# A change to a kernel

A Trainium2 kernel in raw Bass. Each change is traced through the code before it is run; then its result is given, and at the end why.

## The inputs

From the reference program:

~~~python
D_MODEL = 1024
BATCH = 1
SEQ = 512
DEPTH = 2
ATT_HEADS = 8
ATT_KV_HEADS = 2
HEAD_DIM = 64
IDX_HEADS = 8
IDX_DIM = 64
TOPK_MAX = 256
Q_BLOCK = 128
ROPE_THETA = 10000.0
RWKV_HEADS = 4
RWKV_HEAD = 64
RWKV_DECAY_LORA = 32
RWKV_A_LORA = 32
RWKV_MV_LORA = 32
RWKV_GATE_LORA = 64
RWKV_GN_EPS = 64e-5
GDN_HEADS = 4
GDN_HEAD = 64
GDN_CONV = 4
GDN_CHUNK = 64
D_FF = 2816
NORM_EPS = 1e-6
ATT_W = ATT_HEADS * HEAD_DIM
KV_W = ATT_KV_HEADS * HEAD_DIM
RWKV_W = RWKV_HEADS * RWKV_HEAD
GDN_W = GDN_HEADS * GDN_HEAD
MIX_W = ATT_W + RWKV_W + GDN_W
ATT_SPLITS = (ATT_W, KV_W, KV_W, IDX_HEADS * IDX_DIM, IDX_DIM, IDX_HEADS)
RWKV_SPLITS = (RWKV_W, RWKV_W, RWKV_W, RWKV_DECAY_LORA, RWKV_A_LORA, RWKV_GATE_LORA)
GDN_SPLITS = (GDN_W, GDN_W, GDN_W, GDN_W, GDN_HEADS, GDN_HEADS)
RWKV_IN = sum(RWKV_SPLITS)
GROUP_SPLITS = (sum(ATT_SPLITS), RWKV_IN, sum(GDN_SPLITS))
IN_W = sum(GROUP_SPLITS)
DEPTH_2 = 1
MEM_LEN = 256
EPS = 1e-6
FOX_HEADS = 8
FOX_HEAD_DIM = 64
TOP_K = 2
def setup_inputs(seed=0):
    out = dict(first_inputs(seed))
    for name, value in second_inputs(seed + 1).items():
        if name != "x":
            out[name + "_2"] = value
    return out
def setup_inputs(seed=0):
    import zlib
    import numpy as np
    out = dict(_drawn_inputs(seed))
    spreads = {}
    factors = {'att_q_norm': 7.054,
     'att_k_norm': 7.094,
     'rwkv_a0': 3.278,
     'rwkv_gn_w': 5.221,
     'rwkv_gn_b': 4.617,
     'rwkv_v0': 8.0,
     'rwkv_v_down': 7.445,
     'rwkv_v_up': 5.538,
     'gdn_o_norm': 4.659,
     'mem_norm_2': 8.0,
     'mix_norm_2': 4.607,
     'b_forget_2': 3.298,
     'w_alpha_up_2': 2.831,
     'b_alpha_2': 6.7,
     'fox_out_gain_2': 7.544,
     'gla_out_gain_2': 8.0,
     'cross_norm_2': 8.0,
     'moe_norm_2': 4.241,
     'b_router_group_2': 6.172,
     'b_router_expert_2': 28.024,
     'final_norm_2': 8.051}
    for name, (base, spread) in spreads.items():
        noise = np.random.default_rng([zlib.crc32(name.encode()), seed]).standard_normal(out[name].shape)
        drawn = base * np.exp(spread * noise) if base else spread * noise
        out[name] = jnp.asarray(drawn.astype(out[name].dtype))
    for name, factor in factors.items():
        out[name] = (out[name] * factor).astype(out[name].dtype)
    return out
~~~

## The kernel

This version passes the check below. Parts that the changes do not touch are left out, as marked.

~~~python
from contextlib import ExitStack
import concourse.bass as bass
from concourse import mybir
F32 = mybir.dt.float32
F32R = mybir.dt.float32r
U32 = mybir.dt.uint32
I32 = mybir.dt.int32
ALU = mybir.AluOpType
ACT = mybir.ActivationFunctionType
AX = mybir.AxisListType.X
P = 128
DEPTH, D, SEQ, D_FF = 2, 1024, 512, 2816
# ... lines 13 to 22 left out
N_EXPERTS = 16
MORE = 7
BLOCKS = N_EXPERTS + MORE
# ... lines 26 to 28 left out
HD = 64
TOPK = 128
ARENA = 28000
# ... lines 32 to 44 stand in the diff
    "f4 g f2 g f3 g f g f2 p g f3 g f3 g f3 g2 p f3 g2 f g f g f3 g f13 g f2 g f2 p f3 g f g2 f g2 f2 "
    "g3")
CROSS_AT = ARENA - 2 * 4 * MEM
NEG = -1e30
def _columns(widths):
    out, at = {}, 0
    for name, w in widths:
        out[name] = (at, w)
        at += w
    return out, at
# ... lines 55 to 61 stand in the diff
    ("dt_bias", 4), ("o_norm", 2), ("lora_up", 256), ("v_down", 64), ("v_up", 256)])
PAR2, NPAR2 = _columns([
    ("mem_norm", KC), ("mix_norm", KC), ("cross_norm", KC), ("moe_norm", KC), ("final_norm", KC), ("b_forget", 1),
# ... lines 65 to 69 left out
    def step(self, *names):
        self.count += 1
        for name in names:
            assert name not in self.found, name
            self.found[name] = self.count
        return self.sem, 1
    def at(self, *name):
        return self.sem, 1 if self.value is None else self.value[name]
# ... lines 78 to 81 left out
class Silent:
    def wait_ge(self, *a, **k):
        return self
    then_inc = dma_start = matmul = transpose = activation = tensor_tensor = tensor_scalar = wait_ge
    scalar_tensor_tensor = tensor_reduce = reciprocal = memset = tensor_copy = max = match_replace = wait_ge
    tensor_tensor_scan = tensor_tensor_reduce = copy_predicated = indirect_dma_start = wait_ge
def in_turns(turns, strands):
    for turn in turns.split():
# ... lines 90 to 104 left out
def sweep(ap, n):
    return ap.unsqueeze(1).to_broadcast([P, n, ap.shape[-1]])
# ... lines 107 to 112 left out
def heads4(ap):
    return ap.rearrange("p (h t) -> p h t", h=4)
# ... lines 115 to 118 left out
def build(nc, x_in, mem_in, const_in, w1_in, w2_in, y_out):
    with ExitStack() as ctx:
        def sb(name, n):
            return ctx.enter_context(nc.sbuf_tensor(name, [P, n], F32))
        def semaphore(name):
            return ctx.enter_context(nc.semaphore(name))
        pe, act, dve, pool = (Done(semaphore(n)) for n in (
            "matmuls_done", "activations_done", "vectors_done", "pool_done"))
        landed = [semaphore(f"slot{n}_landed") for n in range(RING)]
        par_landed = semaphore("parameters_landed")
        const_landed, mem_landed, y_stored, x_saved, x_back = (
            semaphore(n) for n in ("const_landed", "mem_landed", "y_stored", "x_saved", "x_back"))
        x_landed = [semaphore(f"x_half{n}_landed") for n in range(2)]
        expert_landed = [semaphore(f"expert_slot{n}_landed") for n in range(E_RING)]
        rows_zeroed, rows_scattered = semaphore("rows_zeroed"), semaphore("rows_scattered")
# ... lines 134 to 139 stand in the diff
        xT = sb("xT", KC * SEQ)[:, :].rearrange("p (c t) -> p c t", c=KC)
        xn_at = -(-nc.sbuf_base // 32) * 32
        xn = sb("xn", KC * SEQ)[:, :].rearrange("p (c t) -> p c t", c=KC)
# ... lines 143 to 169 left out
        def C(name, n=None):
            a, w = CONST[name]
            return const[:, a:a + w] if n is None else const[:, a + n * P:a + (n + 1) * P]
# ... lines 173 to 186 left out
        ident, ones, bones = C("ident"), C("ones"), C("bones")
# ... lines 188 to 206 left out
        for at, n, who in ((0, 17, pe), (17, 4, dve), (21, 2, dve), (23, 2, dve), (25, 1, pe)):
# ... lines 208 to 213 left out
        def sync_program(e):
            for k, source in enumerate(sources):
# ... lines 216 to 231 left out
                for l in range(DEPTH):
                    if k == IN_AT[l] + RING:
# ... lines 234 to 239 stand in the diff
                    if k == OUT_AT[l] + RING:
                        e.wait_ge(*pe.at("state", l, NT - 1, 1))
# ... lines 242 to 279 left out
        def square_act(e, tag, i, wait):
            c = norm_order[tag][i]
            if wait is not None:
                e.wait_ge(*wait)
# ... lines 284 to 312 left out
        def norm_pe(e, tag, before=None):
# ... lines 314 to 324 left out
        def norm_dve(e, tag, gains, rows=None):
# ... lines 326 to 331 left out
        def x_hi_act(e, key, gains, c, ready):
            for wait in ready:
                e.wait_ge(*wait)
# ... lines 335 to 474 left out
        def ffn_steps(key):
            for part, pairs in enumerate(FFN_PARTS):
                k, kd = part_slots(key, part)
                for i in range(3 * pairs):
                    gate = i // 2 if i < 2 * pairs and i % 2 else None
                    up = i // 2 - 1 if i and i <= 2 * pairs and i % 2 == 0 else None
# ... lines 481 to 522 left out
        def out_start_pe(e, k, order, ready):
            e.wait_ge(*dve.at("slot", k))
            for i, d in enumerate(order):
                for wait in ready.get(i, []):
                    e.wait_ge(*wait)
# ... lines 528 to 538 left out
        def out_act(e, tag, k, count, more, done, ahead=0, begun=0):
            for n in range(ahead, 1):
                for wait in done[0]:
                    e.wait_ge(*wait)
                split_act(e, k + n)
            for c in range(begun, 2 * count):
                for wait in done.get(c, []):
                    e.wait_ge(*wait)
# ... lines 547 to 551 left out
        def out_dve(e, tag, k, count, more, order, ahead=0, key=None, gains=None, ready=None, begun=0):
# ... lines 553 to 560 left out
            if ready is not None:
                e.wait_ge(*ready)
# ... lines 563 to 597 left out
        def own(e, done):
            e.wait_ge(*done.last())
# ... lines 600 to 604 left out
        def unit_act(e, tag, x, scale, eps_col, wrk, ready):
            for c in range(2):
                for wait in ready:
                    e.wait_ge(*wait)
# ... lines 609 to 616 left out
        def unit_pe(e, tag, wrk, banks, free):
            b_unit[tag] = banks
            yield
            for wait in free:
                e.wait_ge(*wait)
# ... lines 622 to 637 left out
        def heads_pe(e, tag, wrk, stat, b, free):
            yield
            for wait in free:
                e.wait_ge(*wait)
# ... lines 642 to 657 left out
        def heads_act(e, tag, x, scale, eps_col, wrk, stat, b, ready):
            for wait in ready:
                e.wait_ge(*wait)
# ... lines 661 to 668 left out
        def heads_dve(e, tag, x, factor, stat, b):
# ... lines 670 to 672 left out
            yield
            for c in range(2):
                e.wait_ge(*pe.at("head_spread", tag, c))
# ... lines 676 to 689 stand in the diff
                    made.then_inc(*pe.step(("LT", tag, lv, q)))
                    yield
                for i in range(2):
                    q = 2 * part + i
                    e.wait_ge(*act.at("stage", tag, lv, q))
                    for h in range(4):
                        left, right = R.Tt[:, q, h, :], R.W[i][:, h * P:(h + 1) * P]
                        made = e.matmul(B[i][:, h * P:(h + 1) * P], *((left, right) if lv < 6 else (right, left)),
                                        start=True, stop=True)
# ... lines 699 to 713 stand in the diff
                    e.activation(R.W[i], B[i][:, :], ACT.Copy).then_inc(*act.step(("stage", tag, lv, q)))
                    yield
# ... lines 716 to 728 stand in the diff
                    q = 2 * part + i
                    dst, mask = (R.T[:, i], "lev") if lv < 6 else (R.Tt[:, q], "levT")
                    e.wait_ge(*pe.at("TLT", tag, lv, q))
                    e.copy_predicated(dst, sweep(C(mask, lv), 4).bitcast(U32), heads4(B[i][:, :])).then_inc(
                        *dve.step(("T", tag, lv, q)))
                    yield
# ... lines 735 to 747 stand in the diff
        P_LAST = P_ATT + 9
        def rows_room(key, tag, at, rows, first, high):
            N = Room()
            N.key, N.tag, N.at = key, tag, at
            N.rows = [mixed[:, c, :] for c in rows[0]] + [arena[:, a:a + SEQ] for a in rows[1]]
            N.low = [x_lo[:, c, :] for c in rows[0]] + [arena_r(f"rest{key}_{a}", a, SEQ) for a in rows[1]]
            N.first, N.high = arena_r(f"first{key}", first, SLOT), high
            return N
        def high_of(N, n):
            return N.first if n == 1 else N.high[n % 2]
        def layer_rows(l, S, D_):
            at = S.turned_at
            return rows_room(l, ("mix", l), IN_AT[l], (range(4), (at + 2 * SLOT, at + 2 * SLOT + SEQ, S.late_at,
                             S.late_at + SEQ)), D_.qk_at, [arena_r(f"high{l}_{n}", at + n * SLOT, SLOT) for n in range(2)])
# ... lines 762 to 818 left out
        def rows_high_act(e, N):
            for c in norm_order[N.tag]:
                e.wait_ge(*dve.at("normed", N.tag, c))
                e.activation(x_hi[:, c, :], N.rows[c], ACT.Copy).then_inc(*act.step(("rows_high", N.key, c)))
        def rows_low_dve(e, N):
            for i, c in enumerate(norm_order[N.tag]):
                e.wait_ge(*act.at("rows_high", N.key, c))
                e.wait_ge(*pe.at("rows_used", N.key, c))
                e.tensor_tensor(N.low[c], N.rows[c], x_hi[:, c, :].bitcast(F32), ALU.subtract).then_inc(
                    *dve.step(*([("rows_low", N.key)] if i == KC - 1 else [])))
        def projections_act(e, l, R, D_, S, N):
# ... lines 830 to 850 left out
            for n in range(4):
                split_in_act(e, N, 5 + n)
                for c in range(2):
                    i = P_QKVZ + 2 * n + c
                    b = from_bank(i)
                    if n == 3:
                        e.activation(D_.z_[:, c, :], b[:, :], ACT.Silu).then_inc(*act.step(("in", l, i)))
                    else:
                        if n:
                            e.wait_ge(*dve.at("conv", l, n - 1, c))
                        e.activation(D_.raw[c], b[:, :], ACT.Copy).then_inc(*act.step(("in", l, i)))
                    yield
            for n, dst in enumerate((0, 256, 512, 640, 896)):
                if n < 4:
                    split_in_act(e, N, 9 + n)
                for m in range(2):
# ... lines 867 to 872 left out
                    else:
                        e.activation(S.tok[:, ts, dst:dst + 256], b, ACT.Copy).then_inc(*act.step(("in", l, i)))
# ... lines 875 to 882 left out
        def rwkv_room(l, A, S):
# ... lines 884 to 903 left out
            R.AK, R.RB, R.RK = (heads4(S.late[:, n * 512:(n + 1) * 512]) for n in range(3))
# ... lines 905 to 908 left out
        def pair(b):
            return b[:, 0:2 * P].rearrange("p (h t) -> p h t", h=2)
        def scores(e, lhs, rhs, q, b):
            for half in range(2):
                for c in range(2):
                    part = half_of(half)
                    made = e.matmul(b[half][:, c * P:(c + 1) * P], lhs[part, cols_of(c, q)], rhs[part, cols_of(c, q)],
                                    start=True, stop=True)
            return made
        def masked(e, dst, b, mask, *name):
# ... lines 919 to 928 stand in the diff
            l, B, W = R.l, R.B, R.W
            tag = ("rwkv", l)
            yield
            up = par1("lora_up")
            e.wait_ge(*act.at("lora_gate", l))
            for c in range(2):
                for n, (lo, hi) in enumerate(LORA):
                    if 3 * c + n >= 2:
                        e.wait_ge(*act.at("lora", l, 3 * c + n - 2))
                    e.matmul(B[(3 * c + n) % 2][:, :], up[lo:hi, c * P:(c + 1) * P], R.lora[lo:hi, :], start=True,
                             stop=True).then_inc(*pe.step(("up", l, 3 * c + n)))
# ... lines 940 to 950 left out
            if l:
                e.wait_ge(*act.at("low", l))
# ... lines 953 to 962 left out
            for c in range(2):
                e.wait_ge(*dve.at("rk", l, c))
                e.matmul(B[c][:, :], bones, W[c], start=True, stop=True).then_inc(*pe.step(("bonus", l, c)))
                yield
            for n, src in enumerate((flat(R.v_), R.Bt, R.Kt)):
                for c in range(2):
# ... lines 969 to 972 left out
                    for t in range(NT):
                        made = e.transpose(B[c][:, t * P:(t + 1) * P], src[:, cols_of(c, t)], ident)
                    made.then_inc(*pe.step(("turn", l, n, c)))
                    yield
            for part in range(2):
# ... lines 978 to 992 stand in the diff
                yield from inverse_pe(e, tag, R, B, part)
            for q in range(NT):
                for n, (lhs, rhs) in enumerate(((R.Kt, R.At), (R.Bt, R.Rt), (R.Kt, R.Rt))):
                    if n:
                        e.wait_ge(*dve.at(("AK", "RB")[n - 1], l, q))
                    else:
                        e.wait_ge(*(dve.at("state_raw", l, q - 1) if q else dve.at("T", tag, 6, NT - 1)))
                    scores(e, lhs, rhs, q, B).then_inc(*pe.step((("AK", "RB", "RK")[n], l, q)))
# ... lines 1001 to 1003 left out
                for half, c in HEADS:
                    part = half_of(half)
                    e.matmul(B[half][:, c * HD:(c + 1) * HD], R.At[part, cols_of(c, q)], R.scaled[part, c, :],
# ... lines 1007 to 1053 left out
        def rwkv_act(e, R):
            l, B, W = R.l, R.B, R.W
# ... lines 1056 to 1060 left out
            for c in range(2):
                for n, (dst, bias) in enumerate(((R.ld, "w0"), (R.a_, "a0"), (R.g_, None))):
                    b = B[(3 * c + n) % 2]
                    e.wait_ge(*pe.at("up", l, 3 * c + n))
                    if bias:
                        e.activation(dst[:, c, :], b[:, :], ACT.Sigmoid, bias=par1(bias)[:, c:c + 1]).then_inc(
                            *act.step(("lora", l, 3 * c + n)))
                    else:
                        e.activation(dst[:, c, :], b[:, :], ACT.Copy).then_inc(*act.step(("lora", l, 3 * c + n)))
# ... lines 1070 to 1072 left out
            if l:
                e.wait_ge(*pe.at("v_down", l))
                e.activation(W[1][0:32, :], B[0][0:32, :], ACT.Copy).then_inc(*act.step(("low", l)))
            yield
            if l:
                e.wait_ge(*pe.at("v_up", l, 1))
                for c in range(2):
                    e.activation(W[c], B[c][:, :], ACT.Sigmoid, bias=par1("v0")[:, c:c + 1]).then_inc(
# ... lines 1081 to 1096 left out
            for n, dst in enumerate((R.v_tok, R.b_tok, R.k_tok)):
                for c in range(2):
                    e.wait_ge(*pe.at("turn", l, n, c))
                    if n == 0 and c == 0:
                        e.wait_ge(*dve.at("r_read", l))
                    e.activation(dst[:, :, c * P:(c + 1) * P], B[c][:, :].rearrange("p (t n) -> p t n", t=NT),
                                 ACT.Copy).then_inc(*act.step(("tok", l, n, c)))
                    yield
# ... lines 1105 to 1113 stand in the diff
                    yield
                yield from inverse_act(e, tag, R, B, part)
            for q in range(NT):
# ... lines 1117 to 1125 left out
            yield from heads_act(e, ("gn", l), R.y, 1.0 / HD, 2, W, R.stat, B, [dve.at("centred", l, 1)])
            yield
        def rwkv_dve(e, R):
            l, B, W = R.l, R.B, R.W
            tag = ("rwkv", l)
# ... lines 1131 to 1153 left out
            else:
                e.tensor_tensor(df, vf, R.v_, ALU.subtract).then_inc(*dve.step())
                own(e, dve)
                for c in range(2):
                    e.wait_ge(*act.at("v_gate", l, c))
                    e.tensor_tensor(df[:, c, :], df[:, c, :], W[c], ALU.mult).then_inc(*dve.step())
# ... lines 1160 to 1164 left out
            for c in range(2):
                own(e, dve)
                e.tensor_scalar(W[c], R.a_[:, c, :], -1.0, par1("k_a")[:, c:c + 1], ALU.add, ALU.mult).then_inc(
# ... lines 1168 to 1189 left out
            for c in range(2):
                e.scalar_tensor_tensor(out=W[c], in0=R.r_[:, c, :], scalar=par1("r_k")[:, c:c + 1], in1=R.k_[:, c, :],
# ... lines 1192 to 1204 left out
            e.tensor_tensor(R.e_pos, rf, R.e_pos, ALU.mult).then_inc(*dve.step(("r_read", l)))
            for n in range(3):
                for c in range(2):
# ... lines 1208 to 1223 stand in the diff
                    e.wait_ge(*pe.at(("AK", "RB", "RK")[n], l, q))
                    if q == 0:
                        e.wait_ge(*pe.at("rotated", l, NT - 1, 2))
                    masked(e, dst, B, C(mask), ("AK", "RB", "RK")[n], l, q)
# ... lines 1228 to 1295 left out
        def delta_pe(e, R):
            l, B, W = R.l, R.B, R.W
# ... lines 1298 to 1324 left out
            for part in range(2):
                for i in range(2):
# ... lines 1327 to 1329 left out
                    elif part:
                        e.wait_ge(*dve.at("T", tag, 6, 1))
# ... lines 1332 to 1349 left out
                    e.wait_ge(*dve.at("low", l, q))
                    for h in range(4):
                        made = e.transpose(R.D4[:, h * P:(h + 1) * P], R.low[:, h, :], ident)
                    made.then_inc(*pe.step(("Lt", l, q)))
# ... lines 1354 to 1360 left out
            for c in range(2):
                e.wait_ge(*dve.at("T", tag, 6, NT - 1))
# ... lines 1363 to 1414 left out
        def delta_act(e, R):
            l, B, W = R.l, R.B, R.W
            tag = ("delta", l)
            for n, dst in enumerate((R.q_, R.k_, R.v_)):
                for c in range(2):
                    e.wait_ge(*dve.at("conv", l, n, c))
                    e.activation(dst[:, c, :], dst[:, c, :], ACT.Silu).then_inc(*act.step(("conv_out", l, n, c)))
# ... lines 1422 to 1450 left out
            for part in range(2):
                for i in range(2):
# ... lines 1453 to 1458 left out
                    if q == 0:
                        e.wait_ge(*pe.at("in", l, P_LAST))
                    for n in range(2):
                        e.wait_ge(*pe.at(("Lt", "Xt")[n], l, q))
                        e.activation((R.Lt[:, i], R.Xt[:, q])[n], heads4((R.D4, B[0])[n][:, :]), ACT.Copy).then_inc(
# ... lines 1464 to 1466 left out
            for c in range(2):
                e.wait_ge(*pe.at("q_decay", l, c))
                e.activation(W[c], B[c][:, :], ACT.Exp).then_inc(*act.step(("q_decay", l, c)))
# ... lines 1470 to 1485 left out
        def delta_dve(e, R):
            l, B, W = R.l, R.B, R.W
            tag = ("delta", l)
            cw = par1("conv")
            for n, dst in enumerate((R.q_, R.k_, R.v_)):
                for c in range(2):
                    at = 4 * (2 * n + c)
                    e.wait_ge(*act.at("in", l, P_QKVZ + 2 * n + c))
                    e.tensor_scalar(dst[:, c, :], R.raw[c], cw[:, at + 3:at + 4], None, ALU.mult).then_inc(*dve.step())
# ... lines 1495 to 1502 left out
            e.tensor_tensor(R.g, R.small[:, :, 12:16], sweep(par1("dt_bias"), NT), ALU.add).then_inc(*dve.step())
# ... lines 1504 to 1539 left out
            for part in range(2):
                for i in range(2):
                    q = 2 * part + i
                    e.wait_ge(*pe.at("decay", l, q))
                    if i or part:
                        e.wait_ge(*pe.at("Lt", l, q - 1))
                    own(e, dve)
                    e.tensor_tensor(R.dec, heads4(R.D4[:, :]), wide(R.gcum[:, q, :], [P, 4, P]), ALU.subtract).then_inc(
# ... lines 1548 to 1552 left out
                    e.tensor_tensor(R.dec, R.dec, sweep(C("lower"), 4), ALU.mult).then_inc(*dve.step())
                    own(e, dve)
                    for n, dst in enumerate((R.low, R.att)):
                        e.wait_ge(*pe.at(("kk", "qk")[n], l, q))
                        if n:
                            e.wait_ge(*(pe.at("Xt", l, q - 1) if q else pe.at("in", l, P_LAST)))
                        for half in range(2):
                            e.tensor_tensor(dst[:, 2 * half:2 * half + 2, :], pair(B[half]),
                                            R.dec[:, 2 * half:2 * half + 2, :], ALU.mult).then_inc(
                                *dve.step(*([(("low_raw", "att")[n], l, q)] if half else [])))
                        if n == 0:
                            own(e, dve)
# ... lines 1565 to 1579 stand in the diff
                yield
            e.wait_ge(*pe.at("rotated", l, NT - 1, 2))
            e.memset(R.state, 0.0).then_inc(*dve.step(("state0", l)))
# ... lines 1583 to 1658 left out
        def attention_pe(e, M, blocks, first, ready):
            tag, n = M.tag, len(blocks)
            for wait in ready:
                e.wait_ge(*wait)
            for i in range(n + 2):
                if i < n:
                    g, b = first + i, blocks[i]
                    if g:
                        e.wait_ge(*(act if b.mask is None else dve).at("read", tag, g - 1))
                    for m, (left, right) in enumerate(b.products):
                        made = e.matmul(M.SCORES[:, :b.width], left, right, start=m == 0, stop=m == len(b.products) - 1)
                    made.then_inc(*pe.step(("scores", tag, g)))
                yield
                if 1 <= i <= n:
# ... lines 1673 to 1678 left out
                    made.then_inc(*pe.step(("turn", tag, g)))
# ... lines 1680 to 1690 left out
        def attention_dve(e, M, blocks, first, scale):
            tag, n = M.tag, len(blocks)
            for i in range(n + 2):
# ... lines 1694 to 1702 left out
                if i < n:
                    g, b = first + i, blocks[i]
                    mx, nm, sm, iv = stats(M, g)
                    e.wait_ge(*pe.at("scores", tag, g))
                    if b.mask is None:
                        e.tensor_reduce(mx, M.SCORES[:, :b.width], AX, ALU.max).then_inc(*dve.step())
                    else:
                        if g >= 2:
                            e.wait_ge(*pe.at("turn", tag, g - 2))
# ... lines 1712 to 1754 left out
        def dsa_blocks(S, q):
            w, blocks = P * (q + 1), []
# ... lines 1757 to 1801 left out
        def dsa_act(e, S):
# ... lines 1803 to 1848 left out
            e.wait_ge(*pe.at("TLT", ("delta", l), 6, NT - 1))
# ... lines 1850 to 1852 left out
        def dsa_pool(e, S):
            l = S.l
            for t in range(NT):
# ... lines 1856 to 1858 left out
                if t == 0:
                    e.wait_ge(*act.at("in", l, P_LAST))
                if t >= 2:
                    e.wait_ge(*dve.at("rotated", l, t - 2))
                e.tensor_tensor(w3[:, :, 0:32], S.heads[:, t, :, 32:64], sweep(sin[:, 0:32], 20), ALU.mult).then_inc(
                    *pool.step())
                e.tensor_tensor(w3[:, :, 32:64], S.heads[:, t, :, 0:32], sweep(sin[:, 32:64], 20), ALU.mult).then_inc(
# ... lines 1866 to 1869 left out
        def dsa_dve(e, S):
# ... lines 1871 to 1886 left out
            for t in range(NT):
# ... lines 1888 to 1890 left out
                else:
                    e.wait_ge(*act.at("keys", l, NT - 1))
                    e.wait_ge(*act.at("in", l, P_LAST))
                e.tensor_tensor(S.o3, S.heads[:, t], sweep(S.rope[:, t, 0:HD], 20), ALU.mult).then_inc(*dve.step())
# ... lines 1895 to 1902 left out
            for q in range(NT):
                w = P * (q + 1)
                mask = C("cmask")[:, 4 * P - w:4 * P]
                keep, score, spare = S.keeps[q % 2][:, 0:w], S.score[:, :w], S.spare[:, :w]
                if q > 0:
# ... lines 1908 to 1919 left out
                    e.tensor_tensor(score, score, mask, ALU.add).then_inc(*dve.step())
# ... lines 1921 to 1933 left out
                    e.tensor_reduce(S.need, keep, AX, ALU.add).then_inc(*dve.step())
# ... lines 1935 to 1939 left out
                    e.tensor_tensor_scan(spare, ones[:, 0:1].to_broadcast([P, w]), score, 0.0, ALU.mult,
# ... lines 1941 to 1948 left out
                else:
                    e.tensor_copy(keep, mask).then_inc(*dve.step(("keep", l, q)))
                own(e, dve)
                yield
                yield from attention_dve(e, S.attend, dsa_blocks(S, q), 8 * q, HD ** -0.5)
            split_dve(e, OUT_AT[l])
            for n in range(2):
                yield
# ... lines 1957 to 1969 stand in the diff
            F.q_, F.k_ = (A.take(4 * SEQ).rearrange("p (c t) -> p c t", c=4) for _ in range(2))
            F.v = A.take(NT * 512).rearrange("p (t n) -> p t n", t=NT)
# ... lines 1972 to 1994 left out
        def second_pe(e, F, N):
# ... lines 1996 to 2004 left out
            for i, c in enumerate(order):
                e.wait_ge(*dve.at("normed", "mix2", c))
                e.matmul(out[0:48, :], w[:, c, 0:48], N.rows[c], start=i == 0, stop=i == KC - 1).then_inc(
# ... lines 2008 to 2044 left out
        def second_act(e, F, G, N):
# ... lines 2046 to 2057 left out
            for n, (dst, scale) in enumerate(((G.q_, HD ** -0.5), (G.k_, 1.0))):
                for c in range(2):
                    i = Q_GLA + 2 * n + c
                    e.activation(dst[:, c * SEQ:(c + 1) * SEQ], from_bank(i)[:, :], ACT.Copy, scale=scale).then_inc(
# ... lines 2062 to 2097 left out
        def tile_unit_pe(e, tag, q, wrk, heads, sums, stat, b, free):
            for wait in free:
                e.wait_ge(*wait)
# ... lines 2101 to 2119 left out
        def tile_unit_act(e, tag, q, x, wrk, heads, sums, stat, ready):
            for wait in ready:
# ... lines 2122 to 2147 left out
        def fox_blocks(F):
            blocks = []
# ... lines 2150 to 2316 left out
        def gla_dve(e, G):
# ... lines 2318 to 2343 left out
            for q in range(NT):
                for half in range(2):
                    dst, src = pair_of(q, half)
                    e.wait_ge(*pe.at("pair", -1, q, half))
                    e.tensor_tensor(dst, src, sweep(ident, 2), ALU.mult).then_inc(*dve.step(("pair", -1, q, half)))
# ... lines 2349 to 2352 left out
            for lv in range(7):
# ... lines 2354 to 2371 left out
                mask = sweep(C("levT", lv), 2).bitcast(U32)
                for q in range(NT):
                    for half in range(2):
                        dst, src = pair_of(q, half)
# ... lines 2376 to 2440 left out
        def cross_room(F):
            X, A = Room(), Arena(4 * SLOT)
# ... lines 2443 to 2448 left out
        def cross_blocks(X, n):
            blocks = []
# ... lines 2451 to 2618 left out
            e.tensor_tensor(base, base, C("expert"), ALU.subtract).then_inc(*dve.step())
# ... lines 2620 to 2628 left out
            e.scalar_tensor_tensor(out=place, in0=sweep(C("expert"), NT), scalar=float(P), in1=place, op0=ALU.mult,
                                   op1=ALU.add).then_inc(*dve.step())
# ... lines 2631 to 2636 left out
            e.tensor_copy(ids_row, col[:, 264:272]).then_inc(*dve.step(("rows",)))
# ... lines 2638 to 2645 left out
            e.tensor_tensor(seven, sweep(ends, MORE), wide(C("expert")[:, 0:MORE], [P, MORE, 16]), ALU.is_le).then_inc(
                *dve.step())
# ... lines 2648 to 2860 left out
        def experts_sync(e):
            def rows(b):
# ... lines 2863 to 2951 left out
        R, D_, S, N = [], [], [], []
# ... lines 2953 to 2962 left out
        X = cross_room(F)
# ... lines 2964 to 3066 left out
        block = ctx.enter_context(nc.Block())
# ... lines 3068 to 3082 left out
def layout(inputs):
# ... lines 3084 to 3093 left out
        out, at = [], 0
# ... lines 3095 to 3112 left out
    def first_parameters(l):
        lora = np.concatenate([f("rwkv_w_up")[l], f("rwkv_a_up")[l], f("rwkv_g_up")[l]], 0)
        up = np.zeros((P, 256), np.float32)
# ... lines 3116 to 3170 left out
    gate, up = (f(n)[0].reshape(N_EXPERTS, 4, 2, P, 512) for n in ("w_expert_gate_2", "w_expert_up_2"))
    both = np.stack([gate, up], 4).transpose(0, 1, 3, 2, 4, 5).reshape(N_EXPERTS, 4, P, SLOT)
    down = f("w_expert_down_2")[0].reshape(N_EXPERTS, 2, 2, P, D).transpose(0, 1, 3, 2, 4).reshape(N_EXPERTS, 2, P, SLOT)
    slots2 += list(np.concatenate([both, down], 1).reshape(6 * N_EXPERTS, P, SLOT))
    r, s = np.arange(P)[:, None], np.arange(P)[None, :]
    lev = [((r >> (n + 1)) == (s >> (n + 1))) & ((r >> n) % 2 == 1) & ((s >> n) % 2 == 0) for n in range(7)]
    half = HD // 2
    inv = np.float32(10000.0) ** (-np.arange(half, dtype=np.float32) / np.float32(half))
    ang = np.arange(SEQ, dtype=np.float32)[:, None] * inv[None, :]
    cos, sin = np.cos(ang), np.sin(ang)
    rope = np.concatenate([cos, cos, -sin, sin], 1).reshape(NT, P, 2 * P // 2).transpose(1, 0, 2).reshape(P, -1)
# ... lines 3182 to 3188 stand in the diff
            "slots_1": np.stack(slots1), "slots_2": np.stack(slots2)}
def kernel(**inputs):
    import numpy as np
    import concourse.bacc as bacc
    from concourse.bass_utils import run_bass_kernel_spmd
    arrays = layout(inputs)
    nc = bacc.Bacc("TRN2", target_bir_lowering=False, num_devices=1)
    ins = [nc.dram_tensor(n, a.shape, F32, kind="ExternalInput").ap() for n, a in arrays.items()]
    out = nc.dram_tensor("y_t", (P, KC, SEQ), F32, kind="ExternalOutput").ap()
    build(nc, *ins, out)
    r = run_bass_kernel_spmd(nc, [arrays], core_ids=[0])
    y = np.asarray(r.results[0]["y_t"])
    return np.ascontiguousarray(y.transpose(2, 1, 0).reshape(1, SEQ, D))
~~~

## The check

Each version is built for the chip and then run in the instruction-level simulator with its race detector on. The run must end, and the outputs must be finite and agree with the reference within bounds. A version can fail by a data race, a semaphore race, a deadlock, NaN or inf, wrong values, a read of memory that it has not written, or a refusal by the build. The simulator fills memory that was never written with NaN and refuses most reads of bytes that still belong to an earlier tile.

## Change 1, to the kernel above

~~~diff
--- before.py
+++ after.py
@@ -32,13 +32,13 @@
 RWKV_ROOM = 11272
 TURNS = (
     "p2 r p r2 p r2 p r5 p r2 p r p3 r d p3 d p r d p d2 r2 d p r d p r p2 r2 p r4 p2 r2 s p r d s5 "
-    "p3 s2 r2 d r3 s r d2 r s4 r d s4 r d2 s3 r s r3 d s3 r2 s4 r s r s3 r s3 d s15 d r s2 d s d s10 "
-    "r s r2 s r d s r2 s r s3 r3 s r s r3 s r2 s4 r d r2 s2 r2 s r2 s3 r s d s3 d s3 r s3 r s d s2 r "
-    "d s3 r s3 d r s3 d r2 s3 r s2 r d s2 d s2 r2 s2 r2 s2 r2 d s d r d2 r s2 r s d2 r d s r d2 r s d "
-    "r2 d r s3 d r d r d s r d s r d r d s2 r2 d s r s d2 r d2 r s d s r d2 r d2 r d2 s2 r d s2 d r d "
-    "s3 r d s3 d s3 d s r s2 d s3 d r d s3 d r s3 d r s r d s r s3 d s2 d r s2 d r s3 d2 s r s d s d "
-    "r d4 s d s r d s r s d3 s d r d s d3 s2 d3 s d s d s d r d2 r d3 s d s2 r d2 r2 s d3 s r d s r d "
-    "s2 r d r s3 d r s3 d r s d s2 d r s d r s2 r s r d s2 d s3 d r s3 d r d s2 d s r d2 s3 d s d2")
+    "p3 s2 r2 d r3 s d2 r s4 d s4 r d2 s4 r d s3 r s5 r s6 d s15 d s2 d s d s10 r s r2 s r d s r2 s "
+    "r s3 r3 s r s r3 s r2 s4 r d r2 s2 r2 s r2 s3 r s d s3 d s6 r s d s2 d s3 r s3 d s3 d r s5 d "
+    "s2 d s2 r s2 r s2 r s r d r s2 r s d r s r d r s r2 d r s3 d r d r d s r d s r d r d s2 r2 d s "
+    "r s d2 r d2 r s d s r d2 r d2 r d2 s2 r d s2 d r d s3 r d s3 d s3 d s r s2 d s3 d r d s3 d r "
+    "s3 d r s r d s r s3 d s2 r s2 r s3 d s r s2 d r d s d s r d s r s d3 s d r d s d3 s2 d3 s d s "
+    "d s d r d2 r d3 s d s2 r d2 r2 s d3 s r d s r d s2 r d r s3 d r s3 d r s d s2 d r s d r s2 r s "
+    "r d s2 d s3 d r s3 d r d s2 d s r d2 s3 d s d2")
 TURNS_2 = (
     "p6 g p g p3 g2 p g f g p g p g p g p g2 p2 g f3 g f g f g f m4 g f m2 g m2 f3 g f3 g f3 g f3 g p "
     "g f9 m p f2 g2 f g f g f p g f3 g f3 g f3 g2 f3 m p m g f3 g f3 p f3 p g f2 p g f m p g f2 p g "
@@ -55,7 +55,8 @@
 CONST, NCONST = _columns([
     ("ident", P), ("ones", P), ("bones", P), ("rope", NT * 2 * HD), ("cmask", 4 * P), ("upper", P), ("lower", P),
     ("slower", P), ("supper", P), ("lev", 7 * P), ("levT", 7 * P), ("rank4", 4),
-    ("expert", N_EXPERTS)])
+    ("expert", N_EXPERTS), ("block", P)])
+BASE = 8
 PAR1, NPAR1 = _columns([
     ("ffn_norm0", KC), ("ffn_norm1", KC), ("mix_norm", KC), ("qk_norm", 10 * HD), ("mu", 7), ("w0", 2), ("a0", 2),
     ("k_k", 2), ("k_a", 2), ("r_k", 2), ("gn_w", 2), ("gn_b", 2), ("v0", 2), ("conv", 24), ("a_log", 4),
@@ -134,6 +135,9 @@
         rows_landed, rows_stored = ([semaphore(f"rows{n}_{what}") for n in range(2)] for what in ("landed", "stored"))
         rows_back = [semaphore(f"rows_of_tile{n}_back") for n in range(NT)]
         x_rows, y_rows = (nc.dram_tensor(n, (BLOCKS * P, D), F32).ap() for n in ("x_rows", "y_rows"))
+        base_moved = {who: semaphore(f"{who}_base_moved") for who in ("rwkv", "delta")}
+        base_in, base_out = ({who: nc.dram_tensor(f"{who}_base_{what}", (8, P, BASE), F32).ap() for who in base_moved}
+                             for what in ("in", "out"))
         x_aside = nc.dram_tensor("x_aside", (P, KC, SEQ), F32).ap()
         bank = [ctx.enter_context(nc.psum_tensor(f"bank{n}", [P, 512], F32)) for n in range(8)]
         x_at = -(-nc.sbuf_base // 32) * 32
@@ -234,6 +238,9 @@
                         e.wait_ge(*dve.at("normed", ("mix", l), norm_order["mix", l][-1]))
                         e.dma_start(x_aside, xT).then_inc(x_saved, 16)
                     if k == OUT_AT[l]:
+                        for who, room in (("rwkv", R[l]), ("delta", D_[l])):
+                            for part in range(2):
+                                base_sync(e, (who, l), room, part)
                         e.wait_ge(*pe.at("TLT", ("delta", l), 6, NT - 1))
                     if k == OUT_AT[l] + 1:
                         e.wait_ge(*pe.at("scores", ("dsa", l), 8 * NT - 1))
@@ -676,14 +683,83 @@
                 e.scalar_tensor_tensor(out=x[:, c, :], in0=x[:, c, :], scalar=factor, in1=b[c][:, :], op0=ALU.mult,
                                        op1=ALU.mult).then_inc(*dve.step(("unit", tag, c)))
             yield
+        def moved(tag, part, n):
+            return base_moved[tag[0]], 16 * (4 * (2 * tag[1] + part) + n)
+        def base_sync(e, tag, R, part):
+            blocks, solved, rows = base_homes(R)[:3]
+            who = tag[0]
+            e.wait_ge(*dve.at("diagonal", tag, part))
+            e.dma_start(base_in[who].rearrange("m p j -> p m j"), rows.rearrange("p (m j) -> p m j", j=BASE)).then_inc(
+                base_moved[who], 16)
+            e.wait_ge(*moved(tag, part, 1))
+            e.dma_start(blocks, base_in[who].rearrange("m (b j) i -> (m b) (j i)", j=BASE)).then_inc(base_moved[who], 16)
+            e.wait_ge(*dve.at("solved", tag, part))
+            e.dma_start(base_out[who].rearrange("m (b i) c -> (m b) (i c)", i=BASE), solved).then_inc(
+                base_moved[who], 16)
+            e.wait_ge(*moved(tag, part, 3))
+            e.dma_start(rows.rearrange("p (m c) -> p m c", c=BASE), base_out[who].rearrange("m p c -> p m c")).then_inc(
+                base_moved[who], 16)
+        def base_homes(R):
+            n = BASE * BASE
+            return [R.W[1][:, m * n:(m + 1) * n] for m in (0, 1, 2, 3)]
+        def base_dve(e, tag, R, part, high):
+            blocks, solved, rows, products = base_homes(R)
+            matrices = [x.rearrange("p q h t -> p (q h) t") for x in (R.T, R.Lt)]
+            e.wait_ge(*act.at(high, tag[1], 2 * part + 1))
+            e.tensor_tensor(matrices[0], matrices[1], sweep(C("block"), 8), ALU.mult).then_inc(*dve.step())
+            e.memset(solved, 0.0).then_inc(*dve.step())
+            own(e, dve)
+            for m in range(8):
+                e.tensor_reduce(rows[:, m * BASE:(m + 1) * BASE],
+                                matrices[0][:, m, :].rearrange("p (b j) -> p j b", j=BASE), AX, ALU.add).then_inc(
+                    *dve.step(*([("diagonal", tag, part)] if m == 7 else [])))
+            e.memset(solved[:, 0:BASE * BASE:BASE + 1], 1.0).then_inc(*dve.step())
+            yield
+            at = blocks.rearrange("p (j i) -> p j i", i=BASE)
+            out = solved.rearrange("p (i c) -> p i c", c=BASE)
+            e.wait_ge(*moved(tag, part, 2))
+            own(e, dve)
+            e.tensor_copy(solved[:, BASE:BASE + 1], blocks[:, 1:2]).then_inc(*dve.step())
+            for i in range(2, BASE):
+                own(e, dve)
+                terms = products[:, 0:i * i].rearrange("p (c j) -> p c j", j=i)
+                e.tensor_tensor(terms, out[:, 0:i, 0:i].rearrange("p j c -> p c j"), sweep(at[:, 0:i, i], i),
+                                ALU.mult).then_inc(*dve.step())
+                own(e, dve)
+                e.tensor_reduce(out[:, i, 0:i], terms, AX, ALU.add).then_inc(
+                    *dve.step(*([("solved", tag, part)] if i == BASE - 1 else [])))
+            yield
+            e.wait_ge(*moved(tag, part, 4))
+            shape = [P, 4, P // BASE, BASE]
+            kept = C("block").rearrange("p (b j) -> p b j", j=BASE).unsqueeze(1).to_broadcast(shape)
+            for i in range(2):
+                own_rows = rows.rearrange("p (m c) -> p m c", c=BASE)[:, 4 * i:4 * i + 4, :]
+                e.tensor_tensor(R.T[:, i].rearrange("p h (b j) -> p h b j", j=BASE),
+                                own_rows.unsqueeze(2).to_broadcast(shape), kept, ALU.mult).then_inc(
+                    *dve.step(("T", tag, 2, 2 * part + i)))
+            yield
+        def turn_pe(e, tag, R, B, part, lv):
+            for i in range(2):
+                q = 2 * part + i
+                e.wait_ge(*dve.at("T", tag, lv, q))
+                for h in range(4):
+                    made = e.transpose(B[i][:, h * P:(h + 1) * P], R.T[:, i, h, :], ident)
+                made.then_inc(*pe.step(("turn", tag, lv, q)))
+                yield
+        def turn_act(e, tag, R, B, part, lv):
+            for i in range(2):
+                q = 2 * part + i
+                e.wait_ge(*pe.at("turn", tag, lv, q))
+                e.activation(R.Tt[:, q], heads4(B[i][:, :]), ACT.Copy).then_inc(*act.step(("Tt", tag, lv, q)))
+                yield
         def inverse_pe(e, tag, R, B, part):
-            for lv in range(1, 7):
+            for n in range(3):
+                yield
+            yield from turn_pe(e, tag, R, B, part, 2)
+            for lv in range(3, 7):
                 for i in range(2):
                     q = 2 * part + i
-                    if lv > 1:
-                        e.wait_ge(*act.at("Tt", tag, lv - 1, q))
-                    else:
-                        e.wait_ge(*dve.at("start", tag, q))
+                    e.wait_ge(*act.at("Tt", tag, lv - 1, q))
                     for h in range(4):
                         made = e.matmul(B[i][:, h * P:(h + 1) * P], R.Lt[:, i, h, :], R.T[:, i, h, :], start=True,
                                         stop=True)
@@ -699,15 +775,12 @@
                     made.then_inc(*pe.step(("TLT", tag, lv, q)))
                     yield
                 if lv < 6:
-                    for i in range(2):
-                        q = 2 * part + i
-                        e.wait_ge(*dve.at("T", tag, lv, q))
-                        for h in range(4):
-                            made = e.transpose(B[i][:, h * P:(h + 1) * P], R.T[:, i, h, :], ident)
-                        made.then_inc(*pe.step(("turn", tag, lv, q)))
-                        yield
+                    yield from turn_pe(e, tag, R, B, part, lv)
         def inverse_act(e, tag, R, B, part):
-            for lv in range(1, 7):
+            for n in range(3):
+                yield
+            yield from turn_act(e, tag, R, B, part, 2)
+            for lv in range(3, 7):
                 for i in range(2):
                     q = 2 * part + i
                     e.wait_ge(*pe.at("LT", tag, lv, q))
@@ -716,13 +789,12 @@
                 yield
                 yield
                 if lv < 6:
-                    for i in range(2):
-                        q = 2 * part + i
-                        e.wait_ge(*pe.at("turn", tag, lv, q))
-                        e.activation(R.Tt[:, q], heads4(B[i][:, :]), ACT.Copy).then_inc(*act.step(("Tt", tag, lv, q)))
-                        yield
-        def inverse_dve(e, tag, R, B, part):
-            for lv in range(1, 7):
+                    yield from turn_act(e, tag, R, B, part, lv)
+        def inverse_dve(e, tag, R, B, part, high):
+            yield from base_dve(e, tag, R, part, high)
+            yield
+            yield
+            for lv in range(3, 7):
                 yield
                 yield
                 for i in range(2):
@@ -735,13 +807,6 @@
                 if lv < 6:
                     yield
                     yield
-        def identities_pool(e, tag, R, part, ready):
-            for wait in ready:
-                e.wait_ge(*wait)
-            for i in range(2):
-                e.tensor_copy(R.T[:, i], sweep(ident, 4)).then_inc(*pool.step())
-                e.tensor_copy(R.Tt[:, 2 * part + i], sweep(ident, 4)).then_inc(
-                    *pool.step(*([("identities", tag, part)] if i else [])))
         P_LORA, P_SMALL, P_RKV, P_QKVZ, P_ATT = 0, 1, 2, 8, 16
         SPLIT_SLOTS = [(1 + n, P_RKV + 2 * n) for n in range(3)] + [(4 + n, P_QKVZ + 2 * n) for n in range(4)] + [
             (8 + n, P_ATT + 2 * n) for n in range(5)]
@@ -919,10 +984,6 @@
             for half in range(2):
                 e.tensor_tensor(dst[:, 2 * half:2 * half + 2, :], pair(b[half]), sweep(mask, 2), ALU.mult).then_inc(
                     *dve.step(*([name] if half else [])))
-        def first_level(e, dst, b, mask, *name):
-            for half in range(2):
-                e.copy_predicated(dst[:, 2 * half:2 * half + 2, :], sweep(mask, 2).bitcast(U32), pair(b[half])).then_inc(
-                    *dve.step(*([name] if half else [])))
         LORA = ((0, 32), (32, 64), (64, 128))
         HEADS = [(half, c) for c in range(2) for half in range(2)]
         def rwkv_pe(e, R):
@@ -978,15 +1039,11 @@
                 for i in range(2):
                     q = 2 * part + i
                     if i:
-                        e.wait_ge(*dve.at("start", tag, q - 1))
                         e.wait_ge(*act.at("rLt", l, q - 1))
                     elif part:
                         e.wait_ge(*dve.at("T", tag, 6, 1))
                     else:
                         e.wait_ge(*act.at("tok", l, 2, 1))
-                    scores(e, R.At, R.Bt, q, B).then_inc(*pe.step(("AB", l, q)))
-                    yield
-                    e.wait_ge(*dve.at("T0", l, q))
                     scores(e, R.Bt, R.At, q, B).then_inc(*pe.step(("BA", l, q)))
                     yield
                 e.wait_ge(*act.at("rLt", l, 2 * part + 1))
@@ -1105,9 +1162,7 @@
             for part in range(2):
                 for i in range(2):
                     q = 2 * part + i
-                    yield
                     e.wait_ge(*pe.at("BA", l, q))
-                    e.wait_ge(*dve.at("start", tag, q))
                     for half in range(2):
                         e.activation(R.Lt[:, i, 2 * half:2 * half + 2, :], pair(B[half]), ACT.Copy).then_inc(
                             *act.step(*([("rLt", l, q)] if half else [])))
@@ -1208,16 +1263,8 @@
                     yield
             for part in range(2):
                 for i in range(2):
-                    q = 2 * part + i
-                    e.wait_ge(*pe.at("AB", l, q))
-                    if i == 0:
-                        e.wait_ge(*pool.at("identities", tag, part))
-                    first_level(e, R.T[:, i], B, C("lev", 0), "T0", l, q)
-                    yield
-                    e.wait_ge(*pe.at("BA", l, q))
-                    first_level(e, R.Tt[:, q], B, C("levT", 0), "start", tag, q)
-                    yield
-                yield from inverse_dve(e, tag, R, B, part)
+                    yield
+                yield from inverse_dve(e, tag, R, B, part, "rLt")
             e.memset(R.state, 0.0).then_inc(*dve.step())
             for q in range(NT):
                 for n, (mask, dst) in enumerate((("supper", R.AK), ("upper", R.RB), ("upper", R.RK))):
@@ -1565,15 +1612,8 @@
                             e.tensor_tensor(R.low, R.low, wide(R.nb[:, q, :], [P, 4, P]), ALU.mult).then_inc(
                                 *dve.step(("low", l, q)))
                         yield
-                    if i == 0:
-                        e.wait_ge(*pool.at("identities", tag, part))
-                    own(e, dve)
-                    e.copy_predicated(R.T[:, i], sweep(C("lev", 0), 4).bitcast(U32), R.low).then_inc(*dve.step())
-                    e.wait_ge(*act.at("Lt", l, q))
-                    e.copy_predicated(R.Tt[:, q], sweep(C("levT", 0), 4).bitcast(U32), R.Lt[:, i]).then_inc(
-                        *dve.step(("start", tag, q)))
-                    yield
-                yield from inverse_dve(e, tag, R, B, part)
+                    yield
+                yield from inverse_dve(e, tag, R, B, part, "Lt")
             for c in range(2):
                 e.wait_ge(*act.at("q_decay", l, c))
                 e.tensor_tensor(R.q_[:, c, :], R.q_[:, c, :], W[c], ALU.mult).then_inc(*dve.step(("q_decay", l, c)))
@@ -1957,13 +1997,9 @@
         def strands_pool(e, R, D_, S, N):
             for n in range(2, 6):
                 split_in_pool(e, N, n)
-            identities_pool(e, ("rwkv", R.l), R, 0, [pe.at("up", R.l, 5)])
             for n in range(6, IN_SLOTS):
                 split_in_pool(e, N, n)
             dsa_pool(e, S)
-            identities_pool(e, ("rwkv", R.l), R, 1, [dve.at("T", ("rwkv", R.l), 6, 1)])
-            identities_pool(e, ("delta", R.l), D_, 0, [pe.at("in", R.l, P_LAST)])
-            identities_pool(e, ("delta", R.l), D_, 1, [dve.at("T", ("delta", R.l), 6, 1)])
         def fox_room():
             F, A = Room(), Arena()
             F.mem = A.take(KC * MEM).rearrange("p (c m) -> p c m", c=KC)
@@ -3182,7 +3218,7 @@
     cmask = np.concatenate([np.zeros((P, 3 * P)), np.where(s > r, NEG, 0.0)], 1)
     const = np.concatenate([np.eye(P), np.ones((P, P)), (r // HD) == (s // HD), rope, cmask, r <= s, r >= s, r > s,
                             r < s] + lev + [m.T for m in lev] + [np.broadcast_to([[4., 3., 2., 1.]], (P, 4)),
-                            np.broadcast_to(np.arange(N_EXPERTS)[None, :], (P, N_EXPERTS))],
+                            np.broadcast_to(np.arange(N_EXPERTS)[None, :], (P, N_EXPERTS)), (r // BASE) == (s // BASE)],
                            1).astype(np.float32)
     turn = lambda a: np.ascontiguousarray(a.reshape(a.shape[0], KC, P).transpose(2, 1, 0))
     return {"x_t": turn(f("x")[0]), "mem_t": turn(f("mem_2")[0]), "consts": np.ascontiguousarray(const),
~~~

### Trace

1. Hunks in diff order.
 - `TURNS`: fewer `r` and `d` turns.
 - `CONST`: adds `block`, 128 columns; `BASE = 8`.
 - `build`: two `base_moved` semaphores, DRAM `base_in`/`base_out` of (8, 128, 8) for each of rwkv and delta.
 - `sync_program`: four `base_sync` calls per layer at `k == OUT_AT[l]`.
 - New `moved`, `base_sync`, `base_homes` (four 64-column pieces of `R.W[1]`), `base_dve`, `turn_pe`, `turn_act`.
 - `inverse_*`: levels 1 and 2 replaced; the loop starts at 3.
 - `identities_pool`, `first_level` and the AB scores removed, with their waits.
 - rwkv and delta strands: yields changed, `"rLt"`/`"Lt"` passed.
 - `layout`: appends the block mask last.

2. The algebra. Old levels fill T with T·L·T under `lev`, so T = (I − L)^-1, and `R.Lt` holds L transposed. `matrices[0]` becomes Lt times the 8×8 mask. The reduction over b leaves `rows[p, 8m+j]` = L[8b+j, p], with b = p//8. The mask leaves a single nonzero b, so the sum is exact. In rwkv Lt is unmasked, so entries above the diagonal arrive too; step 4 tests whether they are used.

3. The DRAM reshuffle. `"m p j -> p m j"` stores rows as base_in[m, p, i]. `"m (b j) i -> (m b) (j i)"` gives 8·16 = 128 partitions of 64, so `at[:, j, i]` = L[i, j] of one block. The strides merge: m steps 1024, b steps 64. On return, base_out[m, 8b+i, c] lands in `rows[p, m, c]` = T[p, 8b+c]. The head index m = 4i+h agrees with `"p q h t -> p (q h) t"` and with `4 * i:4 * i + 4`.

4. The substitution. Row 1: solved column 8 (i=1, c=0) takes blocks column 1 (j=0, i=1) = L[1,0]. At i=2, terms[c, j] = T[j,c]·L[2,j] over j<2, c<2; the zero fill and unit diagonal give T[2,0] = L[2,0]+L[2,1]T[1,0] and T[2,1] = L[2,1]. At i=4 the product takes 16 columns; at i=7, 49 of 64. Only j<i is read, so the garbage above the diagonal is unused. `own(e, dve)` stands before every dependent read, which the Trainium skill's VectorE page requires, since DRAIN does not make read-after-write safe. The diagonal memset at stride 9 hits columns 0, 9, …, 63 after the zero memset was owned.

5. Spreading. `R.T[:, i]` viewed as [P,4,16,8] takes broadcast rows times broadcast `block`: three free dims, SBUF fp32, all partitions from 0. The result is T after levels 0, 1 and 2, named `("T", tag, 2, q)`. Both `turn_pe` at level 2 and level 3's `act.at("Tt", tag, lv - 1, q)` find their names.

6. Is any semaphore wait ambiguous? For layer 0 part 0 the values are 16, 32, 48, 64; part 1 begins at 64, and layer 1 part 1 ends at 256. DMA 2 is issued after `moved(..., 1)`. DMA 3 follows `solved`, which follows `moved(..., 2)`. DMA 4 follows `moved(..., 3)`. Part 1's DMA 1 follows its `diagonal`, which DVE reaches after `moved(..., 4)`. Only one DMA is in flight per semaphore, so the full 16 identifies it, as the skill's DMA page asks.

7. Do the W[1] pieces race? Before part 0, DVE waits `act.at(high, tag[1], 2 * part + 1)`; that ACT step waited on a later PE instruction than the bonus or norm matmuls that read W. In rwkv's part 1, PE's last read of W[1] is TLT level 6 q=1, which DVE waited for; in delta's part 1 it is the `Lt` transpose of q=3, which DVE's wait on `act.at(high, tag[1], 2 * part + 1)` covers. Afterwards ACT's stage into W[1] follows LT level 3 q=1, then Tt level 2 q=1, then T level 2 q=1, which follows all four DMAs and the last DVE read of `rows`. Reuse of base_in and base_out is behind `moved` 2 and 4. Closed.

8. PSUM banks with AB gone. BA for q=1 rewrites both B banks after `act.at("rLt", l, q - 1)`; ACT is now the only reader. Part 1 waits for T 6 1. `turn_pe` follows T level 2, which follows both rLt copies. In delta, `Lt` of q=1 does not itself cover ACT's `Xt` read of B[0]. PE lines 1354 to 1360, which sit between that transpose and the inverse, are left out; the old LT level 1 needed the same protection, and more urgently. No fault can be shown there.

9. Who replaces the removed identities? T is fully written by the mask product and again by the spread; Tt is fully written by `turn_act` before any matmul reads it. The pool's wait on `pe.at("in", l, P_LAST)` for delta is inherited through ACT's own wait on it before `Lt` of q=0. For rwkv, BA lies after `up` on PE. Closed.

10. Yields agree across engines. The rwkv part is 2 (BA) + 3 (base) + 2 (turn) + 22 = 29 on PE, ACT and DVE; it was 38, so 9 fewer per part. The delta inverse goes from 34 to 27. Aligning the old and new `TURNS` shows nine `r` gone around `r3 s d2 r s4 d s4`, nine around `s6 r s d s2 d`, and seven `d` gone in each of two places. The counts match.

11. Can the serial sync order deadlock? It serves rwkv 0, rwkv 1, delta 0, delta 1. A delta part 0 wait on `moved` before rwkv part 1 finishes would hang DVE. Counting new `r` turns, the first trimmed stretch begins about turn 33, and part 1 comes 29 turns later, about 61 to 68, with base turns near 63 to 66. The trimmed `d` stretch starts after about turn 69. Even if delta's diagonal turn falls one `d` earlier, its `moved` wait falls after rwkv part 1's spread. Delta part 1 is later still. Ordered.

12. Can sync fail to reach OUT_AT in time? The last `p` turn (`p3`) comes at 28 `r` turns, before the first base wait, so loads below OUT_AT do not depend on the inverse through the printed turns. The old code already held sync at `pe.at("TLT", ("delta", l), 6, NT - 1)` there, and the new exchanges precede that wait.

13. Constants: `block` is last in both `CONST` and `layout`, 128 columns each. SBUF grows by 512 bytes per partition; the total cannot be formed from the printed lines.

14. Weighing: no fault follows from the printed lines. The riskiest new access is the DMA traffic through W[1], closed by `e.wait_ge(*moved(tag, part, 4))` ahead of every later writer. The remaining doubt is the turn position of delta part 0 and the unseen Xt wait. The forecast is a pass.

Verdict before the run: it passes the check (chance of passing: 77 in 100).

### Result

The version passed the check. It also gave the right result on a Trainium2 chip.

## Why change 1 passed

A near version deadlocked:

~~~text
DeadlockException: Deadlock detected!
simulate(): machine quiescent with 23 timeline(s) still parked — deadlock:
  Core 0: DVE waits for SP, SP waits for DVE.
  Core 0: DVE is stuck at I-23079 (EventSemaphore, just before kernel.py
~~~

From that version to this one:

~~~diff
--- before.py
+++ after.py
@@ -239,6 +239,6 @@
                         e.dma_start(x_aside, xT).then_inc(x_saved, 16)
                     if k == OUT_AT[l]:
-                        for part in range(2):
-                            for who, room in (("rwkv", R[l]), ("delta", D_[l])):
+                        for who, room in (("rwkv", R[l]), ("delta", D_[l])):
+                            for part in range(2):
                                 base_sync(e, (who, l), room, part)
                         e.wait_ge(*pe.at("TLT", ("delta", l), 6, NT - 1))
~~~

The riskiest place is the order of the exchanges on the sync queue. In-order queues decide it, and the printed code and the message show it. `base_sync` blocks SP in turn on `dve.at("diagonal", tag, part)`, `moved(tag, part, 1)`, `dve.at("solved", tag, part)` and `moved(tag, part, 3)`. DVE in `base_dve` blocks on `moved(tag, part, 2)` and `moved(tag, part, 4)`. SP must therefore serve the exchanges in the order in which DVE meets them.

`TURNS` puts both rwkv parts on DVE before delta part 0 waits for its exchange, and `for who, room in (("rwkv", R[l]), ("delta", D_[l])):` outermost gives SP that order.

The near version had `for part in range(2):` outermost. After rwkv part 0, SP went to delta part 0 and waited for its `diagonal`, while DVE, earlier in its own stream, waited for rwkv part 1's `moved`. That fits "DVE waits for SP, SP waits for DVE". The message names no semaphore, so the exact pair is likely rather than shown.

Within one exchange, one semaphore per `who` with one DMA in flight keeps every multiple of 16 unambiguous, the condition the Trainium skill's DMA page sets.

The trace in hindsight. Step 11 decided it: it named the same kind of hang, a service order on SP that differs from the order of DVE's waits, and closed it from the turns. Its case, DVE waiting in delta part 0 before rwkv part 1 finishes, is the mirror of the near version's, where SP turned to delta part 0 too early. Step 6 closed the shared semaphore with the right values, 64 and 256. 

Step 11's positions are estimates, and the bodies of `in_turns` and of the strand caller are left out; the pass settles that doubt for the simulator, and the correct run on the chip agrees. Step 8's doubt about `Xt` and B[0] rested on left-out PE lines; the race detector found nothing there. Step 7's claim for part 0 also leans partly on left-out PE lines.

To carry over. When one in-order queue serves blocking hand-shakes for several interleaved strands, compare its service order with the order in which the other engine's single stream reaches each wait.
